# A change to a kernel

A Trainium2 kernel in Tile. Each change is traced through the code before it is run; then its result is given, and at the end why.

## The inputs

From the reference program:

~~~python
D_MODEL = 1024
BATCH = 1
SEQ = 512
DEPTH = 2
CTX_LEN = 256
GRID_W = 64
EPS = 1e-6
F_GROUPS = 4
F_GROUP_DIM = D_MODEL // 16
F_WIDTH = F_GROUPS * F_GROUP_DIM
M_HEADS = 4
M_HEAD_DIM = D_MODEL // 16
M_WIDTH = M_HEADS * M_HEAD_DIM
M_CONV_W = 3
M_CHUNK = 128
M_GATES = 2 * 2 * M_HEADS
A_HEADS = 8
A_NOPE = D_MODEL // 16
A_ROPE = D_MODEL // 32
A_V = D_MODEL // 16
A_WIDTH = A_HEADS * A_V
Q_LORA = 3 * D_MODEL // 8
KV_LORA = D_MODEL // 4
ROPE_BASE = 10000.0
Q_BLOCK = 128
D_MIX = F_WIDTH + M_WIDTH + A_WIDTH
IN_SIZES = (F_WIDTH, 2 * M_WIDTH, M_WIDTH, M_WIDTH, M_GATES, Q_LORA, KV_LORA, A_ROPE)
IN_COLS = sum(IN_SIZES)
N_EXPERTS = 16
EC_FACTOR = 2
EXPERT_FF = D_MODEL
kernel_name = "hybrid_fnet_mlstm_mla_ec_diffusion"
_drawn_inputs = setup_inputs
def setup_inputs(seed: int = 0) -> dict:
    key = jax.random.key(seed)
    ks = jax.random.split(key, 24)
    nrm = lambda k, shape, s: jax.random.normal(k, shape, jnp.float32) * s
    L, D = DEPTH, D_MODEL
    return {
        "x": nrm(ks[0], (BATCH, SEQ, D), 1.0),
        "c": nrm(ks[1], (BATCH, D), 1.0),
        "ctx": nrm(ks[2], (BATCH, CTX_LEN, D), 1.0),
        "c_ctx": nrm(ks[3], (D,), 1.0),
        "ada_w": nrm(ks[4], (L, D, 6 * D), 0.5 * D ** -0.5),
        "ada_b": nrm(ks[5], (L, 6 * D), 0.01),
        "norm1_g": 1.0 + nrm(ks[6], (L, D), 0.05),
        "norm2_g": 1.0 + nrm(ks[7], (L, D), 0.05),
        "w_in": nrm(ks[8], (L, D, IN_COLS), D ** -0.5),
        "m_conv_w": nrm(ks[9], (L, M_CONV_W, 2 * M_WIDTH), M_CONV_W ** -0.5),
        "m_conv_b": nrm(ks[10], (L, 2 * M_WIDTH), 0.01),
        "m_ib": nrm(ks[11], (L, 2, M_HEADS), 0.1),
        "m_fb": 3.0 + nrm(ks[12], (L, 2, M_HEADS), 0.5),
        "m_norm_g": 1.0 + nrm(ks[13], (L, M_WIDTH), 0.05),
        "a_qnorm_g": 1.0 + nrm(ks[14], (L, Q_LORA), 0.05),
        "a_wq_up": nrm(ks[15], (L, Q_LORA, A_HEADS * (A_NOPE + A_ROPE)), Q_LORA ** -0.5),
        "a_kvnorm_g": 1.0 + nrm(ks[16], (L, KV_LORA), 0.05),
        "a_wkv_up": nrm(ks[17], (L, KV_LORA, A_HEADS * (A_NOPE + A_V)), KV_LORA ** -0.5),
        "w_out": nrm(ks[18], (L, D_MIX, D), D_MIX ** -0.5),
        "router_w": nrm(ks[19], (L, D, N_EXPERTS), D ** -0.5),
        "e_w_gate": nrm(ks[20], (L, N_EXPERTS, D, EXPERT_FF), D ** -0.5),
        "e_w_up": nrm(ks[21], (L, N_EXPERTS, D, EXPERT_FF), D ** -0.5),
        "e_w_down": nrm(ks[22], (L, N_EXPERTS, EXPERT_FF, D), EXPERT_FF ** -0.5),
        "final_g": 1.0 + nrm(ks[23], (D,), 0.05),
    }
def setup_inputs(seed=0):
    import zlib
    import numpy as np
    out = dict(_drawn_inputs(seed))
    spreads = {}
    factors = {'ctx': 3.354,
     'ada_b': 5.25,
     'norm1_g': 4.107,
     'norm2_g': 3.535,
     'm_conv_b': 8.0,
     'm_ib': 8.0,
     'm_norm_g': 7.721,
     'a_qnorm_g': 8.0,
     'a_kvnorm_g': 8.0}
    for name, (base, spread) in spreads.items():
        noise = np.random.default_rng([zlib.crc32(name.encode()), seed]).standard_normal(out[name].shape)
        drawn = base * np.exp(spread * noise) if base else spread * noise
        out[name] = __import__('jax').numpy.asarray(drawn.astype(out[name].dtype))
    for name, factor in factors.items():
        out[name] = (out[name] * factor).astype(out[name].dtype)
    return out
~~~

## The kernel

This version passes the check below. Parts that the changes do not touch are left out, as marked.

~~~python
import math
from contextlib import ExitStack
import numpy as np
import concourse.bass as bass
import concourse.tile as tile
from concourse import mybir
F = mybir.dt.float32
R = mybir.dt.float32r
U32 = mybir.dt.uint32
AF = mybir.ActivationFunctionType
OP = mybir.AluOpType
AX = mybir.AxisListType
L = 2
D = 1024
TX = 512
TC = 256
T = TX + TC
NT = T // 128
KD = D // 128
NE = 16
CAPX = 64
CAPC = 32
CAP = CAPX + CAPC
SEGS = ((0, TX), (TX, TC))
EPS = 1e-6
BIG = 1e30
ACTS = "natural_log_exp_and_others"
V_ADAB, V_N1, V_N2, V_CW, V_CB, V_QN, V_KVN, V_MN = 0, 48, 56, 64, 76, 80, 83, 85
V_IB, V_FB, V_LAYER = 87, 88, 89
V_FG = L * V_LAYER
V_C = V_FG + 8
NV = V_C + 16
MT_MISC, MT_QK, MT_CKV, MT_CQ, MT_O = 0, 1, 5, 7, 10
NMT = 12
def _layout(a):
# ... lines 36 to 68 left out
    o["wout"] = wo.transpose(0, 3, 2, 4, 1, 5).reshape(L, 4, 128, 2048)
    wr = g["router_w"].reshape(L, KD, 128, NE).transpose(2, 0, 1, 3)
    o["wr"] = wr.reshape(128, L * KD * NE)
    o["eg"], o["eu"], o["ed"] = g["e_w_gate"], g["e_w_up"], g["e_w_down"]
    v = np.zeros((128, NV), np.float32)
    for l in range(L):
# ... lines 75 to 89 left out
    o["vec"] = v
    return {k: np.ascontiguousarray(a) for k, a in o.items()}
def _constants():
    o = {}
# ... lines 94 to 96 left out
    m = np.zeros((2, 128, 128), f32)
    m[0][s[:, None] > s[None, :]] = BIG
    m[1][s[:, None] < s[None, :]] = BIG
    o["masks"] = m.transpose(1, 0, 2).reshape(128, 256)
    cm = np.ones((40, T), f32)
    cm[:, ::128] = 0.0
    o["cmask"] = cm
    sel = np.zeros((128, 8), f32)
    for i in range(4):
        for j in range(2):
            sel[32 * i + j, j] = 1.0
    s16 = np.zeros((128, 16), f32)
    for i in range(4):
# ... lines 110 to 121 left out
    hst[64:] = np.eye(64)
    o["sel"] = np.concatenate([sel, s16, sp.reshape(128, 512), kst, hst], 1)
    rows = np.repeat(np.arange(8, dtype=f32), 64)
    colid = np.tile(np.arange(64, dtype=f32), 8)
    inv = (f32(10000.0) ** (-np.arange(8, dtype=f32) / f32(8))).astype(f32)
    ang = np.concatenate([rows[:, None] * inv, colid[:, None] * inv], -1).astype(f32)
    cs, sn = np.cos(ang).astype(f32).T, np.sin(ang).astype(f32).T
    c32 = np.concatenate([cs, cs], 0)
# ... lines 130 to 133 left out
    o["rope"] = np.concatenate([np.concatenate([one, c32, s32], 0), np.concatenate([c32, s32, one], 0)], 1)
    t = 2 * np.pi * (np.arange(512)[:, None] * np.arange(257)[None, :] % 512) / 512
    tab = np.concatenate([np.cos(t), np.sin(t)[:, 1:256]], 1) / 16.0
    o["dft"] = tab.reshape(4, 128, 512).transpose(1, 0, 2).reshape(128, 2048).astype(f32)
    j = np.arange(64)[:, None] * np.arange(64)[None, :] % 64
    c64, s64 = np.cos(2 * np.pi * j / 64), np.sin(2 * np.pi * j / 64)
    ch = np.zeros((128, 2, 3, 128))
# ... lines 141 to 145 left out
            ch[q, k, 2, q] = s64 * f
    o["ch"] = ch.reshape(128, 768).astype(f32)
    o["iota"] = np.broadcast_to(np.arange(512, dtype=f32), (128, 512))
    return {k: np.ascontiguousarray(a) for k, a in o.items()}
def weave(a, b):
    done = [False, False]
    while not all(done):
        for i, g in enumerate((a, b)):
            if not done[i]:
                try:
                    next(g)
                except StopIteration:
                    done[i] = True
VEARLY = 1
XB = 4
class _Filler:
    def __init__(self, f, layer, j):
        self.f, self.layer, self.j = f, layer, j
    def __call__(self):
        self.f(self.layer, self.j)
class _Kernel:
    def __init__(self, es, tc, io, out, dbg=None):
        self.es, self.tc, self.nc, self.io, self.out = es, tc, tc.nc, io, out
        self.dbg = dbg or {}
        self.nscr = 0
        nc = self.nc
        sb = self.sb = self.pool("sb", 1)
        self.ps = es.enter_context(tc.tile_pool(name="ps", bufs=2, space=bass.MemoryType.PSUM))
        self.dram = es.enter_context(tc.tile_pool(name="dram", bufs=1, space=bass.MemoryType.DRAM))
        nc.scalar.preload_act_table_set(ACTS)
        self.ring = self.pool("ring", 1)
        self.XT = {}
        self.vec = sb.tile([128, NV], F, name="vec")
        nc.sync.dma_start(self.vec, io["vec"])
        self.ident = sb.tile([128, 128], F, name="ident")
        nc.sync.dma_start(self.ident, io["ident"])
        self.sel = sb.tile([128, 728], F, name="sel")
        nc.sync.dma_start(self.sel, io["sel"])
        self.iota = sb.tile([128, 512], F, name="iota")
        self.ones = sb.tile([128, 128], F, name="ones")
        nc.vector.memset(self.ones, 1.0)
        nc.sync.dma_start(self.iota, io["iota"])
        self.mod = [[sb.tile([128, 2, 2], F, name=f"mod{l}_{j}") for j in range(24)] for l in range(L)]
        self.cs = sb.tile([128, KD, 32], F, name="cs")
        self.fillers = []
        self.sq = {}
    def pool(self, name, bufs, **kw):
        return self.es.enter_context(self.tc.tile_pool(name=name, bufs=bufs, **kw))
    def big(self):
        return self.ps.tile([128, 1024], F, name="big", tag="big", bufs=3)
    def small(self):
        return self.ps.tile([128, 512], F, name="sm", tag="sm", bufs=2)
    def dump(self, name, ap):
        if name in self.dbg:
            self.nc.sync.dma_start(self.dbg[name], ap)
    def mm(self, out, a, b, start, stop):
        self.nc.tensor.matmul(out, a, b, start=start, stop=stop)
    def tr(self, out, in_):
        p = in_.shape[0]
        self.nc.tensor.transpose(out, in_, self.ident[:p, :p])
    def low(self, out, x, h, eng=None):
        (eng or self.nc.vector).tensor_tensor(out=out, in0=x, in1=h.bitcast(F), op=OP.subtract)
    def copy(self, out, x):
        self.nc.scalar.activation(out, x, AF.Copy)
    def vslice(self, l, off, n=1):
        b = l * V_LAYER + off
        return self.vec[:, b:b + n]
    def newton(self, r, v, t):
        nc = self.nc
        nc.vector.scalar_tensor_tensor(t, r, -0.5, r, op0=OP.mult, op1=OP.mult)
        nc.vector.tensor_tensor(out=t, in0=t, in1=v, op=OP.mult)
        nc.vector.scalar_tensor_tensor(r, t, 1.5, r, op0=OP.add, op1=OP.mult)
    def rstd(self, r, v, t):
        nc = self.nc
        nc.scalar.activation(t, v, AF.Ln)
        nc.scalar.activation(r, t, AF.Exp, scale=-0.5)
        self.newton(r, v, t)
    def log_sigmoid(self, out, x):
        nc = self.nc
        nc.scalar.activation(out, x, AF.Abs)
        nc.scalar.activation(out, out, AF.Exp, scale=-1.0)
        nc.scalar.activation(out, out, AF.Ln, bias=1.0)
        nc.vector.scalar_tensor_tensor(out, x, 0.0, out, op0=OP.min, op1=OP.subtract)
    def place(self, i, dt=F):
        return self.sb.tile([128, XB, T], dt, name=f"X{i}", tag=f"X{i}", bufs=1)
    def load_x(self, i, src, w=slice(0, T)):
        x = self.place(i)
        for k in range(XB):
            self.XT[i * XB + k] = x[:, k]
            self.nc.sync.dma_start(x[:, k, w], src[i * XB + k, :, w])
    def scratch(self):
        self.nscr += 1
        return self.ring.tile([128, 1024], R, name="scr", tag=("wH", "wL")[self.nscr % 2], bufs=2)[:, 0:T].bitcast(F)
    def slot(self, dt=F, name="s3"):
        return self.s3.tile([128, T], dt, name=name, tag="s3", bufs=self.nslot)
    def square(self, m, x, w, scratch, eng=None):
        nc = self.nc
        eng = eng or nc.gpsimd
        sq = scratch()
        nc.scalar.activation(sq[:, w], x[:, w], AF.Square)
        s = self.sq.get(w.start, []) if m else []
        if len(s) > 1:
            eng.tensor_tensor(out=s[0][:, w], in0=s[0][:, w], in1=s[1][:, w], op=OP.add)
        self.sq[w.start] = s[0:1] + [sq]
    def rstd_cols(self, nt, dim):
        nc = self.nc
        ps = self.small()
        ends = sorted(self.sq) + [128 * nt]
        for a, b in zip(ends, ends[1:]):
            x, y = self.sq.pop(a)
            nc.vector.tensor_tensor(out=x[:, a:b], in0=x[:, a:b], in1=y[:, a:b], op=OP.add)
            for t in range(a // 128, b // 128):
                self.mm(ps[:, 2 * t:2 * t + 2], x[:, t * 128:(t + 1) * 128], self.ones[:, 0:2], True, True)
        c = self.sb.tile([128, 3, NT], F, name="rc", tag="rc", bufs=2)
        v, u, r = (c[:, i, 0:nt] for i in range(3))
        nc.vector.tensor_scalar(v, ps[:, 0:2 * nt:2], 1.0 / dim, EPS, op0=OP.mult, op1=OP.add)
        self.rstd(r, v, u)
        return r
    def spread(self, r, nt):
        ps = self.big()
        for t in range(nt):
            d = self.sb.tile([128, 128], F, name="dg", tag="dg", bufs=3)
            self.nc.vector.tensor_scalar(d, self.ident, r[:, t:t + 1], None, op0=OP.mult)
            self.mm(ps[:, t * 128:(t + 1) * 128], self.ones, d, True, True)
        return ps
    def halves(self, x, w, name="hl"):
        h, lo = self.slot(R, name + "H"), self.slot(R, name + "L")
        self.copy(h[:, w], x[:, w])
        self.low(lo[:, w], x[:, w], h[:, w])
        return h, lo
    def piece(self, src, n=2048, pool=None):
        raw = (pool or self.ring).tile([128, 2048], F, name="raw", tag="raw", bufs=4 if pool else 2)
        self.nc.sync.dma_start(raw[:, :n], src)
        return raw
    def split(self, raw, eng=None, pool=None):
        n = raw.shape[1]
        h, lo = ((pool or self.ring).tile([128, 1024], R, name=t, tag=t, bufs=2) for t in ("wH", "wL"))
        self.copy(h[:, :n], raw)
        self.low(lo[:, :n], raw, h[:, :n], eng)
        return h[:, :n], lo[:, :n]
    def fill(self, n=1):
        for _ in range(n):
            if self.fillers:
                self.fillers.pop(0)()
    def mm3(self, ps, w, h, segs, ks):
        (wh, wl), (hh, hl) = w, h
        for i, k in enumerate(ks):
            f, e = i == 0, i == len(ks) - 1
            for a, n in segs:
                self.mm(ps[:, a:a + n], wh(k), hh(k, a, n), f, False)
                self.mm(ps[:, a:a + n], wh(k), hl(k, a, n), False, False)
            for a, n in segs:
                self.mm(ps[:, a:a + n], wl(k), hh(k, a, n), False, e)
    def conditioning(self):
        nc = self.nc
        c = self.vec[:, V_C:V_C + 16].rearrange("p (k s) -> p k s", s=2)
        nc.vector.memset(self.cs.rearrange("p a b -> p (a b)"), 0.0)
        cs = self.cs[:, :, 0:2]
        nc.scalar.activation(cs, c, AF.Exp, scale=-1.0)
        nc.vector.tensor_scalar(cs, cs, 1.0, None, op0=OP.add)
        nc.vector.reciprocal(cs, cs)
        nc.vector.tensor_tensor(out=cs, in0=cs, in1=c, op=OP.mult)
    def ada(self, l, j, pool=None):
        nc = self.nc
        raw = self.piece(self.io["ada"][l, j], pool=pool)
        ps = self.small()
        for i in range(2):
            for g in range(4):
                k = 2 * g + i
                self.mm(ps[32 * g:32 * g + 32, 0:256], self.cs[:, k, :], raw[:, k * 256:(k + 1) * 256], i == 0, i == 1)
        row = self.sb.tile([128, 256], F, name="arow", tag="arow", bufs=2)
        self.copy(row, ps[:, 0:256])
# ... lines 318 to 324 left out
    def md(self, l, b, s):
        return self.mod[l][b // 2][:, b % 2, s:s + 1]
    def gain(self, l, which, p):
        nc = self.nc
        x = self.mod[l][4 + 12 * which + p]
        g = self.vslice(l, (V_N2 if which else V_N1) + 2 * p, 2)
        nc.vector.tensor_scalar(x, x, 1.0, None, op0=OP.add)
        nc.vector.tensor_tensor(out=x, in0=x, in1=g.unsqueeze(2).to_broadcast([128, 2, 2]), op=OP.mult)
    def attention(self, l):
        nc, io, tc = self.nc, self.io, self.tc
        ctxout = l < L - 1
        segs = SEGS if ctxout else SEGS[:1]
        hi = T if ctxout else TX
        nt = NT if ctxout else 4
        w = slice(0, hi)
        full = slice(0, T)
        with ExitStack() as es:
            P = lambda name, bufs=1, **kw: es.enter_context(tc.tile_pool(name=f"{name}{l}", bufs=bufs, **kw))
# ... lines 343 to 350 left out
            else:
                home = self.dram.tile([KD, 128, T], F, name=f"home{l}")
# ... lines 353 to 359 left out
            if l == 0:
                win[0] = self.piece(io["win"][l, 0])
                with tc.tile_pool(name="ada0", bufs=1, side="right") as ap:
# ... lines 363 to 367 left out
            mp = esr.enter_context(tc.tile_pool(name=f"mp{l}", bufs=1, side="right"))
            masks = mp.tile([128, 2, 128], F, name="masks")
# ... lines 370 to 386 left out
            def group(mt, sg):
                if mt // 2 not in win:
                    win.clear()
                    win[mt // 2] = self.piece(io["win"][l, mt // 2])
                wh, wl = self.split(win[mt // 2][:, 1024 * (mt % 2):1024 * (mt % 2) + 1024], nc.gpsimd)
                self.fill()
                ps = self.big()
                self.mm3(ps, (lambda k: wh[:, k * 128:(k + 1) * 128], lambda k: wl[:, k * 128:(k + 1) * 128]), hh, sg, list(range(KD)))
                return ps
# ... lines 396 to 433 left out
            va = mp.tile([128, NT, 4, 65], F, name="va")
# ... lines 435 to 437 left out
                def ckv(m):
                    ps = group(MT_CKV + m, SEGS)
                    ckvT.append(self.slot(name="ckvT"))
                    self.copy(ckvT[m], ps[:, 0:T])
                def cq(m):
                    ps = group(MT_CQ + m, segs)
                    cqT.append(self.slot(name="cqT"))
                    self.copy(cqT[m][:, w], ps[:, w])
                def gate(m):
                    ps = group(MT_O + m, segs)
                    self.log_sigmoid(so[m][:, w], ps[:, w])
                    nc.scalar.activation(so[m][:, w], so[m][:, w], AF.Exp)
# ... lines 450 to 461 left out
                def putf(t, ps):
                    self.copy(fH[t // 3][:, t % 3], ps)
                    self.low(fL[t // 3][:, t % 3], ps, fH[t // 3][:, t % 3])
# ... lines 465 to 474 left out
            def chain():
                yield from self.mlstm_rows(l, mp, gi, gf)
                yield from self.mlstm(l, mp, qk, va, masks, nt)
# ... lines 478 to 482 left out
            P = lambda name: self.em.enter_context(tc.tile_pool(name=f"{name}{l}", bufs=1, side="right"))
# ... lines 484 to 487 left out
            def done(m):
                self.square(m, self.XT[m], w, self.slot)
                self.route_block(l, m, segs)
# ... lines 491 to 506 left out
    def mlstm_rows(self, l, mp, gi, gf):
# ... lines 508 to 519 left out
        M = rw("M")
        m = mp.tile([40, 8], F, name="m")
# ... lines 522 to 527 left out
        G = [self.slot(name=f"G{d}") for d in range(2)]
        for d in range(2):
            nc.gpsimd.memset(G[d], 0.0)
        Mt = rw("Mt")
        def put(dst, q, src, scale=None):
            o = dst[0][q:q + 8, :]
            q2 = q if dst[1] is not dst[0] else 32
            for x, y in ((o[:, TX:T], src[0:8, 0:TC]), (o[:, 0:TX], src[0:8, TC:T]), (dst[1][q2:q2 + 8, 0:T][:, ::-1], src[32:40, :])):
                if scale is None:
                    nc.vector.tensor_copy(x, y)
                else:
                    nc.scalar.activation(x, y, AF.Exp, scale=scale)
        yield
        put([Mt, Mt], 0, M)
        Md = self.dram.tile([8, T], F, name=f"Md{l}")
# ... lines 543 to 545 left out
        last = ch(M)[:, :, 127:128].to_broadcast([40, NT, 128])
# ... lines 547 to 558 left out
        ar = mp.tile([40, 8], F, name="ar")
        nc.vector.tensor_tensor(out=ar[:, 0:NT], in0=m[:, 0:NT], in1=ch(M)[:, :, 127], op=OP.subtract)
        nc.scalar.activation(ar[:, 0:NT], ar[:, 0:NT], AF.Exp)
        ps = self.small()
        for i in range(4):
            self.mm(ps[:, i * 8:i * 8 + NT], self.sel[0:40, 24 + 128 * i:24 + 128 * (i + 1)], ar[:, 0:NT], True, True)
        ast = mp.tile([128, 4, 8], F, name="ast")
        nc.vector.tensor_copy(ast[:, :, 0:NT], ps[:, 0:32].rearrange("p (a b) -> p a b", b=8)[:, :, 0:NT])
        GT = mp.tile([128, NT, 2, 4, 4], F, name="GT")
# ... lines 568 to 575 left out
    def mlstm(self, l, mp, qk, va, masks, nt):
# ... lines 577 to 580 left out
        C = mp.tile([128, 2, NT, 2, 130], F, name="C")
        nc.gpsimd.memset(C.rearrange("p a b c d -> p (a b c d)"), 0.0)
        for j in range(NT - 1):
            for d in range(2):
                t = order[d][j]
                kw = mp.tile([128, 4, 64], F, name="kw", tag="kw", bufs=3)
# ... lines 587 to 602 left out
        for t in range(nt):
            sl = slice(t * 128, (t + 1) * 128)
            S = self.big()
# ... lines 606 to 609 left out
            for d in range(2):
                j = order[d].index(t)
                mb = mp.tile([128, 4, 128], F, name="mb", tag="mb", bufs=2)
# ... lines 613 to 616 left out
                E = mp.tile([128, 512], F, name="E", tag="E", bufs=2)
# ... lines 618 to 627 left out
                nm = mp.tile([128, 4, 65], F, name="nm", tag="nm", bufs=2)
                nc.vector.tensor_tensor(out=nm, in0=v4(ps[:, 512:772]), in1=col(t, d, 1).unsqueeze(2).to_broadcast([128, 4, 65]), op=OP.mult)
                nc.vector.tensor_tensor(out=nm, in0=nm, in1=v4(ps[:, 0:260]), op=OP.add)
                dn = mp.tile([128, 4], F, name="dn", tag="dn", bufs=2)
# ... lines 632 to 642 left out
    def mlstm_end(self, l, mp, so, y, nt, w):
        nc, hs = self.nc, self.hs
        ss = mp.tile([128, 3, NT * 4], F, name="ss")
        for t in range(nt):
            sq = mp.tile([128, 4, 64], F, name="sq", tag="kw", bufs=3)
# ... lines 648 to 662 left out
        nc, io = self.nc, self.io
        raw = self.piece(io["ch"], T)
# ... lines 665 to 707 left out
    def latents(self, l, src, off, w, dim):
        for k, x in enumerate(src):
            self.square(k, x, w, self.slot, self.nc.vector)
        r = self.spread(self.rstd_cols(w.stop // 128, dim), w.stop // 128)
        yield
        out = []
        for i, x in enumerate(src):
            self.nc.vector.scalar_tensor_tensor(x[:, w], x[:, w], self.vslice(l, off + i), r[:, w], op0=OP.mult, op1=OP.mult)
            out.append(self.halves(x, w, "n"))
        yield
        return out
    def rotary_keys(self, krr):
        nc = self.nc
        rk = self.slot(name="rk")
        nc.sync.dma_start(rk[64:128, :], self.io["rope"][64:128, 0:T])
        nc.vector.tensor_tensor(out=krr[64:128, :], in0=krr[64:128, :], in1=rk[64:128, :], op=OP.mult)
        ps = self.big()
        for a, n in SEGS:
            self.mm(ps[:, a:a + n], self.sel[64:128, 536:664], krr[64:128, a:a + n], True, True)
        return self.halves(ps, slice(0, T), "kr")
    def values(self, l, nkv):
        wh, wl = self.split(self.piece(self.io["wkv"][l][:, 0:1024], 1024)[:, 0:1024])
# ... lines 730 to 744 left out
    def mla(self, l, y, segs, w, nt, home):
        nc, io, tc = self.nc, self.io, self.tc
        scale = 96.0 ** -0.5
        nq, nkv, kr = self.lat
        with tc.tile_pool(name=f"ma{l}", bufs=1, side="right") as wp:
            rope = wp.tile([128, 2, T], F, name="rope")
# ... lines 751 to 782 left out
            def keys(blk):
                return (0, SEGS) if blk < 2 else (TX, SEGS[1:])
            def scores(hd, blk, i):
# ... lines 786 to 793 left out
                st = wp.tile([128, 4], F, name="st", tag="st", bufs=8)
# ... lines 795 to 801 left out
            def turn(hd, blk, i, pr):
                k0, _ = keys(blk)
                kn = (T - k0) // 128
                if i == 0:
                    pts[hd, blk] = [wp.tile([128, 6, 256], R, name="pt", tag="pt", bufs=4) for _ in range(2)]
                pt = pts[hd, blk]
                ps = self.big()
                for k in range(kn):
                    self.tr(ps[:, k * 128:(k + 1) * 128], pr[:, k0 + k * 128:k0 + (k + 1) * 128])
                pv = ps[:, 0:kn * 128].rearrange("p (a b) -> p a b", b=128)
                o = slice(i * 128, (i + 1) * 128)
                self.copy(pt[0][:, 0:kn, o], pv)
                self.low(pt[1][:, 0:kn, o], pv, pt[0][:, 0:kn, o])
            def values(hd, blk):
# ... lines 816 to 820 left out
                for k in range(kn):
                    v = vHL[hd // XB][:, hd % XB, k0 // 128 + k, :]
                    self.mm(ps, v, pt[0][:, k, :], k == 0, False)
                    self.mm(ps, v, pt[1][:, k, :], False, k == kn - 1)
                hv = wp.tile([64, 256], F, name="hv", tag="hv", bufs=2)
                self.copy(hv, ps[64:128, :])
                nc.vector.tensor_tensor(out=yr[p][64 * h:64 * h + 64, blk * 256:blk * 256 + 256], in0=ps[0:64, :], in1=hv, op=OP.add)
            units = [(hd, blk, i) for hd in range(8) for blk in range(nt // 2) for i in range(2)]
            LAG = 5
            probs = {}
            prep(0)
            for n in range(len(units) + LAG + 1):
                if n < len(units):
                    u = units[n]
                    probs[n] = scores(*u)
                    if u[1:] == (0, 1) and u[0] < 7:
                        prep(u[0] + 1)
                m = n - LAG
                if 0 <= m < len(units):
                    turn(*units[m], probs.pop(m))
                m = n - LAG - 1
                if 0 <= m < len(units) and units[m][2] == 1:
                    values(*units[m][:2])
                    if units[m][1] == nt // 2 - 1:
# ... lines 845 to 849 left out
            for k, x in enumerate(y[0:4] + [yr[p] for p in range(4)]):
                y[k] = self.halves(x, w, "y")
    def route_begin(self, l, segs):
        nc, mo = self.nc, self.mo
        wr = self.slot(name="wr")[:, 0:KD * NE].rearrange("p (k e) -> p k e", k=KD)
        nc.sync.dma_start(wr.rearrange("p k e -> p (k e)"), self.io["wr"][:, l * KD * NE:(l + 1) * KD * NE])
        ws = self.slot(name="ws")[:, 0:256].rearrange("p (k s e) -> p k s e", k=KD, s=2)
        wg = self.slot(name="wg")[:, 0:512].rearrange("p (k s e) -> p k s e", k=KD, s=2)
        nc.gpsimd.memset(wg, 0.0)
        for p in range(KD // 2):
            for s in range(len(segs)):
                q = slice(2 * p, 2 * p + 2)
                for o, j in ((ws[:, q, s, :], 12), (wg[:, q, s, 0:NE], 16)):
                    nc.vector.tensor_tensor(out=o, in0=wr[:, q, :], in1=self.mod[l][j + p][:, :, s:s + 1].to_broadcast([128, 2, NE]), op=OP.mult)
        self.wg, self.lsh = wg, []
        for s in range(len(segs)):
            ps = self.small()
            for k in range(KD):
                self.mm(ps[:, 0:NE], self.ones, ws[:, k, s, :], k == 0, k == KD - 1)
            self.lsh.append(mo.tile([128, NE], F, name=f"lsh{s}"))
            self.copy(self.lsh[s], ps[:, 0:NE])
        self.hsh = []
        for s in range(len(segs)):
            for i in range(2):
                ps = self.small()
                for k in range(4):
                    d = self.sb.tile([128, 128], F, name="dg", tag="dg", bufs=3)
                    nc.gpsimd.tensor_scalar(d, self.ident, self.md(l, 24 + 4 * i + k, s), 1.0, op0=OP.mult, op1=OP.mult)
                    self.mm(ps[:, k * 128:(k + 1) * 128], self.ones, d, True, True)
                self.hsh.append(self.slot(name="hsh")[:, 0:512])
                self.copy(self.hsh[-1], ps)
    def route_block(self, l, m, segs):
        x = self.slot(name="xg")
        for s, (a, n) in enumerate(segs):
            self.nc.scalar.activation(x[:, a:a + n], self.XT[m][:, a:a + n], AF.Copy, scale=self.md(l, 32 + m, s))
        self.xg.append(x)
        if m % 4 == 3:
            if m == 3:
                self.lps = self.big()
            for g in range(4):
                k = m - 3 + g
                for s, (a, n) in enumerate(segs):
                    self.mm(self.lps[32 * g:32 * g + 32, a:a + n], self.wg[:, k, s, :], self.XT[k][:, a:a + n], m == 3, m == KD - 1)
    def route_end(self, l, segs):
        nc, mo = self.nc, self.mo
        ctxout = len(segs) > 1
        nt = (segs[-1][0] + segs[-1][1]) // 128
        w = slice(0, 128 * nt)
        lg = self.slot(name="lg")
        self.copy(lg[:, w], self.lps[:, w])
        r = self.rstd_cols(nt, D)
        ps = self.small()
        for t in range(nt):
            self.mm(ps[:, t * NE:(t + 1) * NE], lg[:, t * 128:(t + 1) * 128], self.sel[:, 8:24], True, True)
        lv = ps[:, 0:nt * NE].rearrange("p (t e) -> p t e", e=NE)
        sm = mo.tile([128, 3, NT], F, name="sm")
        af = mo.tile([128, NT, NE], F, name="af")
        bc = lambda x: x.unsqueeze(2).to_broadcast([128, nt, NE])
        nc.vector.tensor_tensor(out=af[:, 0:nt], in0=lv, in1=bc(r), op=OP.mult)
        for s, (a, n) in enumerate(segs):
            t = slice(a // 128, (a + n) // 128)
            nc.vector.tensor_tensor(out=af[:, t], in0=af[:, t], in1=self.lsh[s].unsqueeze(1).to_broadcast([128, n // 128, NE]), op=OP.add)
        nc.vector.tensor_reduce(out=sm[:, 0, 0:nt], in_=af[:, 0:nt], axis=AX.X, op=OP.max)
        nc.vector.tensor_tensor(out=af[:, 0:nt], in0=af[:, 0:nt], in1=bc(sm[:, 0, 0:nt]), op=OP.subtract)
        nc.scalar.activation(af[:, 0:nt], af[:, 0:nt], AF.Exp)
        nc.vector.tensor_reduce(out=sm[:, 1, 0:nt], in_=af[:, 0:nt], axis=AX.X, op=OP.add)
        nc.vector.reciprocal(sm[:, 2, 0:nt], sm[:, 1, 0:nt])
        afp = mo.tile([128, 2, 96], F, name="afp")
        nc.gpsimd.memset(afp, -1.0)
        for u in range(2):
            av = afp[:, u, 0:16 * nt].rearrange("p (q e) -> p q e", e=32)[:, :, 0:NE]
            nc.vector.tensor_tensor(out=av, in0=af[:, u:nt:2], in1=sm[:, 2, u:nt:2].unsqueeze(2).to_broadcast([128, nt // 2, NE]), op=OP.mult)
        ps = self.small()
        for u in range(2):
            self.tr(ps[0:96, u * 128:(u + 1) * 128], afp[:, u, :])
        A = self.slot(name="A")[0:96, 0:256]
        nc.vector.tensor_copy(A, ps[0:96, 0:256])
        self.hd = self.dram.tile([nt * 128, D], F, name=f"hd{l}")
        for t in range(nt):
            ps = self.big()
            sl = slice(t * 128, (t + 1) * 128)
            for k in range(KD):
                self.tr(ps[:, k * 128:(k + 1) * 128], self.xg[k][:, sl])
            for i in range(2):
                h = self.slot(name="ht")[:, 0:512]
                sh, p = self.hsh[(0 if t < TX // 128 else 2) + i], ps[:, 512 * i:512 * i + 512]
                if t == 0:
                    nc.vector.scalar_tensor_tensor(h, p, r[:, t:t + 1], sh, op0=OP.mult, op1=OP.add)
                else:
                    nc.scalar.activation(h, p, AF.Copy, scale=r[:, t:t + 1])
                    nc.gpsimd.tensor_tensor(out=h, in0=h, in1=sh, op=OP.add)
                nc.sync.dma_start(self.hd[sl, 512 * i:512 * i + 512], h)
        val = mo.tile([96, CAPX], F, name="val")
        idx = mo.tile([96, CAPX], U32, name="idx")
        for j in range(CAPX // 8):
            c = slice(8 * j, 8 * j + 8)
            nc.vector.max(out=val[:, c], in_=A)
            nc.vector.max_index(out=idx[:, c], in_max=val[:, c], in_values=A)
            if j < CAPX // 8 - 1:
                nc.vector.match_replace(out=A, in_to_replace=val[:, c], in_values=A, imm_value=-1.0)
        fx = mo.tile([96, CAPX], F, name="fx")
        nc.vector.tensor_copy(fx, idx)
        mv = mo.tile([NE, 4, CAPX], F, name="mv")
        nc.vector.tensor_copy(mv[:, 0, :], val[32:48, :][:, ::-1])
        nc.vector.tensor_scalar(mv[:, 1, :], fx[32:48, :][:, ::-1], 256.0, None, op0=OP.add)
        nc.vector.tensor_tensor(out=mv[:, 2, :], in0=val[0:16, :], in1=mv[:, 0, :], op=OP.is_ge)
        nc.vector.tensor_tensor(out=mv[:, 3, :], in0=fx[0:16, :], in1=mv[:, 1, :], op=OP.subtract)
        nc.vector.tensor_tensor(out=mv[:, 3, :], in0=mv[:, 3, :], in1=mv[:, 2, :], op=OP.mult)
        nc.vector.tensor_tensor(out=fx[0:16, :], in0=mv[:, 3, :], in1=mv[:, 1, :], op=OP.add)
        nc.vector.tensor_tensor(out=val[0:16, :], in0=val[0:16, :], in1=mv[:, 0, :], op=OP.max)
        ps = self.small()
        self.tr(ps[0:64, 0:96], val)
        self.tr(ps[0:64, 96:192], fx)
        gw = mo.tile([CAP, NE], F, name="gw")
        gx = mo.tile([CAP, NE], U32, name="gx")
        ix = mo.tile([128, NE // 2], F, name="ix")
        ic = mo.tile([128, NE // 4], F, name="ic")
        nc.vector.tensor_copy(gx[0:64, :], ps[0:64, 96:112])
        if ctxout:
            nc.vector.tensor_scalar(gx[64:96, :], ps[0:32, 160:176], float(TX), None, op0=OP.add)
        nc.vector.tensor_copy(gw[0:64, :], ps[0:64, 0:16])
        for q in range(2):
            nc.vector.tensor_copy(ix[64 * q:64 * q + 64, :], ps[0:64, 96 + q:112:2])
        if ctxout:
            nc.vector.tensor_copy(gw[64:96, :], ps[0:32, 64:80])
            for q in range(4):
                nc.vector.tensor_copy(ic[32 * q:32 * q + 32, :], ps[0:32, 160 + q:176:4])
        self.routed = gw, gx, ix, ic
    def prefetch(self, l):
        i = self.npre
        self.npre += 1
        wn, e, k = self.plan[i]
        pool = ([self.er] * 4 + [self.ring] * 2 + [self.ring2] * 2)[i % 8]
        raw = pool.tile([128, 2048], F, name="raw", tag="raw", bufs=4 if pool is self.er else 2)
        if 6 <= i < 10:
            self.nc.gpsimd.tensor_copy(raw[0:1, 0:1], self.first[0:1, 0:1])
        self.nc.sync.dma_start(raw.rearrange("p (k n) -> p k n", k=2), self.io[wn][l, e, k * 128:(k + 2) * 128, :].rearrange("(k p) n -> p k n", p=128))
        self.raws.append(raw)
    def moe(self, l):
        nc, io, tc = self.nc, self.io, self.tc
        ctxout = l < L - 1
        segs = SEGS if ctxout else SEGS[:1]
        cap = CAP if ctxout else CAPX
        w = slice(0, T if ctxout else TX)
        nt = NT if ctxout else 4
        hd = self.hd
        gw, gx, ix, ic = self.routed
        with ExitStack() as es:
            P = lambda name, **kw: es.enter_context(tc.tile_pool(name=f"{name}{l}", bufs=1, **kw))
            self.ring2 = P("ring2")
            ep = P("ep")
            def gather(e):
                xe = ep.tile([CAP, D], F, name="xe", tag="xe", bufs=2)
                nc.gpsimd.indirect_dma_start(out=xe[0:cap, :], out_offset=None, in_=hd[:, :], in_offset=bass.IndirectOffsetOnAxis(ap=gx[0:cap, e:e + 1], axis=0))
                return xe
            def turn(src, name):
                h, lo = (ep.tile([128, KD, CAP], R, name=name + x, tag=name + x, bufs=2) for x in "HL")
                for i in range(2):
                    ps = self.small()
                    for k in range(4):
                        c = (4 * i + k) * 128
                        self.tr(ps[:, k * 128:k * 128 + cap], src[0:cap, c:c + 128])
                    pv = ps.rearrange("p (k c) -> p k c", c=128)[:, :, 0:cap]
                    ks = slice(4 * i, 4 * i + 4)
                    self.copy(h[:, ks, 0:cap], pv)
                    self.low(lo[:, ks, 0:cap], pv, h[:, ks, 0:cap])
                return h, lo
            def product(wname, e, x, mid=None):
                xh, xl = x
                ps = self.big()
                halves = (slice(0, 512), slice(512, 1024))
                ws = {}
                def term(t, k, i, f, z):
                    for c in halves:
                        self.mm(ps[0:cap, c], t[:, k, 0:cap], ws[k][i][:, c], f, z)
                for k in range(KD):
                    if k % 2 == 0:
                        raw = self.raws.pop(0)
                        if self.npre < len(self.plan):
                            self.prefetch(l)
                    self.nsplit += 1
                    wh, wl = self.split(raw[:, k % 2 * 1024:k % 2 * 1024 + 1024], nc.gpsimd if k in (2, 5) or self.nsplit <= 2 else None, (self.ring, self.ring2)[self.nsplit // 2 % 2])
                    ws[k] = wh, wl
                    term(xh, k, 0, k == 0, False)
                    if k > 0:
                        for j in ((0, 1) if k == 1 else (k,)):
                            term(xl, j, 0, False, False)
                        term(xh, k - 1, 1, False, False)
                    if k == KD - 1:
                        term(xh, k, 1, False, True)
                    if k == KD - 4 and mid:
                        mid()
                return ps
            def hidden(pg, pu, last):
                sg = ep.tile([CAP, D], F, name="sg", tag="sg", bufs=1)
                silu = nc.scalar.activation(sg[0:cap, :], pg[0:cap, :], AF.Silu)
                if last:
                    with tc.issue_after(silu.ins):
                        nc.scalar.preload_act_table_set(ACTS)
                nc.vector.tensor_tensor(out=sg[0:cap, :], in0=sg[0:cap, :], in1=pu[0:cap, :], op=OP.mult)
                return sg
            def scatter(tok, sel, s, last):
                a, n = SEGS[s]
                for m in range(KD):
                    ps = self.small()[:, 0:n]
                    c = slice(m * 128, (m + 1) * 128)
                    self.mm(ps, tok[0][:, c], sel, True, False)
                    self.mm(ps, tok[1][:, c], sel, False, True)
                    x = self.XT[m][:, a:a + n]
                    nc.vector.scalar_tensor_tensor(x, ps, self.md(l, 40 + m, s), x, op0=OP.mult, op1=OP.add)
                    if last:
                        self.square(m, self.XT[m], slice(a, a + n), self.scratch)
                if last and s == len(segs) - 1:
                    self.rc = self.rstd_cols(nt, D)
            yt = [None, None]
            def collect(e, ps):
                for s in range(len(segs)):
                    rows, per = (slice(0, 64), 2) if s == 0 else (slice(64, 96), 4)
                    size = rows.stop - rows.start
                    q = e % per
                    if q == 0:
                        yt[s] = [ep.tile([128, D], R, name=f"y{s}", tag=f"y{s}{i}", bufs=2 if s == 0 else 1) for i in range(2)]
                    h, lo = yt[s]
                    o = slice(size * q, size * (q + 1))
                    nc.scalar.activation(h[o, :], ps[rows, :], AF.Copy, scale=gw[rows, e:e + 1])
                    nc.vector.scalar_tensor_tensor(lo[o, :], ps[rows, :], gw[rows, e:e + 1], h[o, :].bitcast(F), op0=OP.mult, op1=OP.subtract)
                    if q == per - 1:
                        n = SEGS[s][1]
                        oh = ep.tile([128, 512], R, name="oh", tag="oh", bufs=1)
                        nc.vector.tensor_scalar(oh[:, 0:n], self.iota[:, 0:n], (ix, ic)[s][:, e // per:e // per + 1], None, op0=OP.is_equal)
                        scatter((h, lo), oh[:, 0:n], s, e == NE - 1)
            self.first = gather(0)
            x = turn(self.first, "x")
            xe = {1: gather(1)}
            for _ in range(2):
                self.prefetch(l)
            nx = {}
            def turnx(e):
                if e < NE:
                    nx["x"] = turn(xe.pop(e), "x")
                    if e + 1 < NE:
                        xe[e + 1] = gather(e + 1)
            def turnh(sg):
                nx["h"] = turn(sg, "h")
            pg = product("eg", 0, x)
            for e in range(NE):
                sg = hidden(pg, product("eu", e, x, lambda: turnx(e + 1)), e == NE - 1)
                if e + 1 < NE:
                    x = nx["x"]
                    pg = product("eg", e + 1, x, lambda: turnh(sg))
                else:
                    turnh(sg)
                collect(e, product("ed", e, nx["h"]))
    def finish(self):
        nc, tc = self.nc, self.tc
        w = slice(0, TX)
        with tc.tile_pool(name="fin", bufs=1) as fp:
            for k in range(KD):
                nc.scalar.activation(self.XT[k][:, w], self.XT[k][:, w], AF.Copy, scale=self.vec[:, V_FG + k:V_FG + k + 1])
            for t in range(TX // 128):
                ps = self.big()
                sl = slice(t * 128, (t + 1) * 128)
                for k in range(KD):
                    self.tr(ps[:, k * 128:(k + 1) * 128], self.XT[k][:, sl])
                y = fp.tile([128, D], F, name="y", tag="y", bufs=4)
                for i in range(2):
                    c = slice(512 * i, 512 * i + 512)
                    if i == 0:
                        nc.scalar.activation(y[:, c], ps[:, c], AF.Copy, scale=self.rc[:, t:t + 1])
                    else:
                        nc.vector.tensor_scalar(y[:, c], ps[:, c], self.rc[:, t:t + 1], None, op0=OP.mult)
                    nc.sync.dma_start(self.out[sl, c], y[:, c])
    def build(self):
        self.plan = [(n, e, k) for e, n in [(0, "eg")] + [x for e in range(NE) for x in ((e, "eu"), (e + 1, "eg"), (e, "ed")) if x[0] < NE] for k in range(0, KD, 2)]
        self.raws, self.nsplit, self.ring2 = [], 0, None
        for l in range(L):
            with ExitStack() as self.em:
                self.attention(l)
                self.moe(l)
        self.finish()
def kernel(**inputs):
    import concourse.bacc as bacc
    from concourse.bass_utils import run_bass_kernel_spmd
    arrays = {**_layout(inputs), **_constants()}
    nc = bacc.Bacc("TRN2", target_bir_lowering=False, num_devices=1)
    io = {k: nc.dram_tensor(f"in_{k}", a.shape, F, kind="ExternalInput").ap() for k, a in arrays.items()}
    out = nc.dram_tensor("out_y", (TX, D), F, kind="ExternalOutput").ap()
    with tile.TileContext(nc) as tc:
        with ExitStack() as es:
            _Kernel(es, tc, io, out).build()
    r = run_bass_kernel_spmd(nc, [{f"in_{k}": a for k, a in arrays.items()}], core_ids=[0])
    return np.ascontiguousarray(np.asarray(r.results[0]["out_y"]).reshape(1, TX, D))
~~~

## The check

Each version is built for the chip and then run in the instruction-level simulator with its race detector on. The run must end, and the outputs must be finite and agree with the reference within bounds. A version can fail by a data race, a semaphore race, a deadlock, NaN or inf, wrong values, a read of memory that it has not written, or a refusal by the build. The simulator fills memory that was never written with NaN and refuses most reads of bytes that still belong to an earlier tile. Tile gives a tile its slot at its first write; tiles of one tag take their slots in the order in which the code first writes them, while other ready work may be reordered; a deadlock over slots is found when the kernel is built.

## Change 1, to the kernel above

~~~diff
--- before.py
+++ after.py
@@ -158,6 +158,7 @@
                     done[i] = True
 VEARLY = 1
 XB = 4
+HALVES = (slice(0, 512), slice(512, 1024))
 class _Filler:
     def __init__(self, f, layer, j):
         self.f, self.layer, self.j = f, layer, j
@@ -978,12 +979,13 @@
     def prefetch(self, l):
         i = self.npre
         self.npre += 1
-        wn, e, k = self.plan[i]
+        wn, e, k, c = self.plan[i]
+        nk = 2048 // (c.stop - c.start)
         pool = ([self.er] * 4 + [self.ring] * 2 + [self.ring2] * 2)[i % 8]
         raw = pool.tile([128, 2048], F, name="raw", tag="raw", bufs=4 if pool is self.er else 2)
         if 6 <= i < 10:
             self.nc.gpsimd.tensor_copy(raw[0:1, 0:1], self.first[0:1, 0:1])
-        self.nc.sync.dma_start(raw.rearrange("p (k n) -> p k n", k=2), self.io[wn][l, e, k * 128:(k + 2) * 128, :].rearrange("(k p) n -> p k n", p=128))
+        self.nc.sync.dma_start(raw.rearrange("p (k n) -> p k n", k=nk), self.io[wn][l, e, k * 128:(k + nk) * 128, c].rearrange("(k p) n -> p k n", p=128))
         self.raws.append(raw)
     def moe(self, l):
         nc, io, tc = self.nc, self.io, self.tc
@@ -1014,22 +1016,42 @@
                     self.copy(h[:, ks, 0:cap], pv)
                     self.low(lo[:, ks, 0:cap], pv, h[:, ks, 0:cap])
                 return h, lo
+            def parts(raw, k):
+                self.nsplit += 1
+                return self.split(raw[:, k % 2 * 1024:k % 2 * 1024 + 1024], nc.gpsimd if k in (2, 5) or self.nsplit <= 2 else None, (self.ring, self.ring2)[self.nsplit // 2 % 2])
+            def product_by_halves(x, after):
+                xh, xl = x
+                ps = self.big()
+                late = []
+                for i in range(8):
+                    if i % 2 == 0:
+                        raw = self.raws.pop(0)
+                    wh, wl = parts(raw, i)
+                    now, then = [], []
+                    for j in range(2):
+                        k = 2 * (i % 4) + j
+                        f = slice(512 * j, 512 * j + 512)
+                        now.append((xh, k, wh[:, f], k == 0, False))
+                        (now if i else then).append((xl, k, wh[:, f], False, False))
+                        then.append((xh, k, wl[:, f], False, k == KD - 1))
+                    for c, terms in ((HALVES[i // 4], now), (HALVES[max(i - 1, 0) // 4], late), (HALVES[1], then if i == 7 else [])):
+                        for t, k, m, f, z in terms:
+                            self.mm(ps[0:cap, c], t[:, k, 0:cap], m, f, z)
+                    late = then
+                    after(i, ps)
             def product(wname, e, x, mid=None):
                 xh, xl = x
                 ps = self.big()
-                halves = (slice(0, 512), slice(512, 1024))
                 ws = {}
                 def term(t, k, i, f, z):
-                    for c in halves:
+                    for c in HALVES:
                         self.mm(ps[0:cap, c], t[:, k, 0:cap], ws[k][i][:, c], f, z)
                 for k in range(KD):
                     if k % 2 == 0:
                         raw = self.raws.pop(0)
                         if self.npre < len(self.plan):
                             self.prefetch(l)
-                    self.nsplit += 1
-                    wh, wl = self.split(raw[:, k % 2 * 1024:k % 2 * 1024 + 1024], nc.gpsimd if k in (2, 5) or self.nsplit <= 2 else None, (self.ring, self.ring2)[self.nsplit // 2 % 2])
-                    ws[k] = wh, wl
+                    ws[k] = parts(raw, k)
                     term(xh, k, 0, k == 0, False)
                     if k > 0:
                         for j in ((0, 1) if k == 1 else (k,)):
@@ -1048,36 +1070,52 @@
                         nc.scalar.preload_act_table_set(ACTS)
                 nc.vector.tensor_tensor(out=sg[0:cap, :], in0=sg[0:cap, :], in1=pu[0:cap, :], op=OP.mult)
                 return sg
-            def scatter(tok, sel, s, last):
+            def scatter(s, sel, ms, last=False):
                 a, n = SEGS[s]
-                for m in range(KD):
+                for m in ms:
                     ps = self.small()[:, 0:n]
                     c = slice(m * 128, (m + 1) * 128)
-                    self.mm(ps, tok[0][:, c], sel, True, False)
-                    self.mm(ps, tok[1][:, c], sel, False, True)
+                    self.mm(ps, yt[s][0][:, c], sel, True, False)
+                    self.mm(ps, yt[s][1][:, c], sel, False, True)
                     x = self.XT[m][:, a:a + n]
                     nc.vector.scalar_tensor_tensor(x, ps, self.md(l, 40 + m, s), x, op0=OP.mult, op1=OP.add)
                     if last:
-                        self.square(m, self.XT[m], slice(a, a + n), self.scratch)
-                if last and s == len(segs) - 1:
-                    self.rc = self.rstd_cols(nt, D)
+                        self.square(m, self.XT[m], slice(a, a + n), lambda: self.er.tile([128, 2048], F, name="sq", tag="raw", bufs=4)[:, 0:T])
             yt = [None, None]
-            def collect(e, ps):
-                for s in range(len(segs)):
-                    rows, per = (slice(0, 64), 2) if s == 0 else (slice(64, 96), 4)
-                    size = rows.stop - rows.start
+            kinds = ((0, slice(0, 64), 2), (1, slice(64, 96), 4))[:len(segs)]
+            def weigh(e, ps, c):
+                for s, rows, per in kinds:
                     q = e % per
-                    if q == 0:
+                    if q == 0 and c.start == 0:
                         yt[s] = [ep.tile([128, D], R, name=f"y{s}", tag=f"y{s}{i}", bufs=2 if s == 0 else 1) for i in range(2)]
                     h, lo = yt[s]
+                    size = rows.stop - rows.start
                     o = slice(size * q, size * (q + 1))
-                    nc.scalar.activation(h[o, :], ps[rows, :], AF.Copy, scale=gw[rows, e:e + 1])
-                    nc.vector.scalar_tensor_tensor(lo[o, :], ps[rows, :], gw[rows, e:e + 1], h[o, :].bitcast(F), op0=OP.mult, op1=OP.subtract)
-                    if q == per - 1:
-                        n = SEGS[s][1]
-                        oh = ep.tile([128, 512], R, name="oh", tag="oh", bufs=1)
-                        nc.vector.tensor_scalar(oh[:, 0:n], self.iota[:, 0:n], (ix, ic)[s][:, e // per:e // per + 1], None, op0=OP.is_equal)
-                        scatter((h, lo), oh[:, 0:n], s, e == NE - 1)
+                    nc.scalar.activation(h[o, c], ps[rows, c], AF.Copy, scale=gw[rows, e:e + 1])
+                    nc.vector.scalar_tensor_tensor(lo[o, c], ps[rows, c], gw[rows, e:e + 1], h[o, c].bitcast(F), op0=OP.mult, op1=OP.subtract)
+            def onehot(e, s, per):
+                n = SEGS[s][1]
+                oh = ep.tile([128, 512], R, name="oh", tag="oh", bufs=2)[:, 0:n]
+                nc.vector.tensor_scalar(oh, self.iota[:, 0:n], (ix, ic)[s][:, e // per:e // per + 1], None, op0=OP.is_equal)
+                return oh
+            def collect(e, ps):
+                weigh(e, ps, slice(0, D))
+                for s, rows, per in kinds:
+                    if e % per == per - 1:
+                        scatter(s, onehot(e, s, per), range(KD))
+            def collect_last(i, ps):
+                e = NE - 1
+                if i == 5:
+                    weigh(e, ps, HALVES[0])
+                    self.oh = [onehot(e, s, per) for s, _, per in kinds]
+                elif i >= 6:
+                    for s, _, _ in kinds:
+                        scatter(s, self.oh[s], range(2 * i - 12, 2 * i - 10), True)
+                if i == 7:
+                    weigh(e, ps, HALVES[1])
+                    for s, _, _ in kinds:
+                        scatter(s, self.oh[s], range(4, 8), True)
+                    self.rc = self.rstd_cols(nt, D)
             self.first = gather(0)
             x = turn(self.first, "x")
             xe = {1: gather(1)}
@@ -1099,7 +1137,10 @@
                     pg = product("eg", e + 1, x, lambda: turnh(sg))
                 else:
                     turnh(sg)
-                collect(e, product("ed", e, nx["h"]))
+                if e + 1 < NE:
+                    collect(e, product("ed", e, nx["h"]))
+                else:
+                    product_by_halves(nx["h"], collect_last)
     def finish(self):
         nc, tc = self.nc, self.tc
         w = slice(0, TX)
@@ -1120,7 +1161,8 @@
                         nc.vector.tensor_scalar(y[:, c], ps[:, c], self.rc[:, t:t + 1], None, op0=OP.mult)
                     nc.sync.dma_start(self.out[sl, c], y[:, c])
     def build(self):
-        self.plan = [(n, e, k) for e, n in [(0, "eg")] + [x for e in range(NE) for x in ((e, "eu"), (e + 1, "eg"), (e, "ed")) if x[0] < NE] for k in range(0, KD, 2)]
+        self.plan = [(n, e, k, slice(0, D)) for e, n in [(0, "eg")] + [x for e in range(NE) for x in ((e, "eu"), (e + 1, "eg"), (e, "ed")) if x[0] < NE] for k in range(0, KD, 2)][:-4]
+        self.plan += [("ed", NE - 1, k, c) for c in HALVES for k in range(0, KD, 4)]
         self.raws, self.nsplit, self.ring2 = [], 0, None
         for l in range(L):
             with ExitStack() as self.em:
~~~

### Trace

1. The diff, hunk by hunk.
   - `HALVES` becomes a module global holding two column slices of 512.
   - `prefetch` unpacks four fields. `nk = 2048 // (c.stop - c.start)` shapes the DMA view of `raw`.
   - `parts` takes over the split and the `nsplit` count. `product_by_halves` is new: one `big` tile (two banks) and tags wH/wL. `product` uses `HALVES` and `parts`.
   - `scatter` takes `(s, sel, ms, last)` and reads `yt[s]`. The squares of the last expert move from `self.scratch` (ring wH/wL) to `self.er`, tag `raw`, bufs 4.
   - `collect` splits into `weigh`, `onehot` (tag `oh`, bufs 1 to 2), `collect` and `collect_last`.
   - The loop uses `product_by_halves` for e = 15. `build` replaces the last four plan entries.

2. Plan. The pair list for e = 15 is `(15,"eu")`, then `(16,"eg")` which the filter drops, then `(15,"ed")`. So `[:-4]` removes exactly ed/15 with k = 0, 2, 4, 6. The added entries are (k=0, half 0), (4, half 0), (0, half 1), (4, half 1). The length stays 48·4 = 192. For c = 0:1024, nk = 2, the old transfer. For a half, nk = 4: `raw` viewed as [128, 4, 512], source rows k·128 to (k+4)·128 by 512 columns, rearranged to the same shape. With k = 4 the rows end at 1024, in bounds. All 2048 columns of `raw` are written.

3. Does `product_by_halves` have its four raws, given that it never calls `prefetch`? The start of `npre` is in left-out lines. The pool cycle (four er, two ring, two ring2) and the two `prefetch` calls after `ring2` opens point to six before and two in `moe`: eight ahead. Then after 184 pops `npre` is 192. The 47 earlier products pop 188, leaving entries 188 to 191. Even a smaller lead would only matter if it were under four, and `product` pops four with a refill each. Those four sit at i%8 = 4, 5, 6, 7: ring, ring, ring2, ring2.

4. Indexing of the halves product. `parts(raw, i)` takes columns `i % 2 * 1024`: two blocks of 512.
   - i=0: raw 188, blocks k = 0, 1. i=1: k = 2, 3. i=2: raw 189, k = 4, 5. i=3: k = 6, 7. i=4 to 7 repeat for half 1.
   - The formula `k = 2 * (i % 4) + j` gives the same k values, and `wh[:, f]` with f = 512j picks block j. The match holds on every trip.

5. Terms. i=0: `now` = xh·wh for k=0 (start) and k=1; `then` = xl·wh and xh·wl for both, run as `late` at i=1 into `HALVES[0]`. i=3: `then` ends with (xh, 7, wl, stop). i=4: `now` goes to `HALVES[1]`, with start at k=0 and xl·wh already in `now` because i is nonzero; `late` goes to `HALVES[max(3,0)//4]` = half 0 and closes bank 0. i=7: `now`, `late` of i=6, then `then` into half 1, stop last. Every k gets xh·wh, xl·wh and xh·wl once in each half. The shadowed names `k` and `f` are reassigned before use; `i` is not shadowed. The two groups sit in different 2 KiB banks, so the start on bank 1 clears no bits of bank 0 (PSUM page of the Trainium skill: the zero region is one bank).

6. Are split tiles still live when `late` reads them? At step i the terms use tiles of i and i−1 only. Pools alternate every two splits with two buffers each, and `product` has the same span through `xh, k - 1, 1`. A third split in one pool comes well after the last use of the first.

7. When is bank 0 read? `weigh(e, ps, HALVES[0])` comes at i=5, after the stop traced at i=4. PE is then writing bank 1. The skill's collision rule is per bank and quadrant, so readers of bank 0 do not meet those writes. Half 1 is weighed at i=7 after the `then` terms, because `after(i, ps)` follows the loop over groups.

8. `weigh` at e=15: s=0 has q=1, so `yt[0]` is the pair made at e=14 with `slice(0, D)`, whose start is 0. s=1 has q=3, its pair made at e=12. Rows 0:64 go to 64:128 and 64:96 to 96:128, as before. Each half writes columns c of `h` and `lo` before the scatters: at i=6 and 7, m = 0, 1 and 2, 3 read columns under 512; m = 4..7 read after half 1 is weighed. All eight m are covered once per segment.

9. One-hots. At i=5 `self.oh` holds one entry in layer 1 and two in layer 0, indexed by s. Both live until the last scatter, and bufs=2 holds both. Columns 7 of `ix` and 3 of `ic` exist. Earlier one-hots have their readers earlier in program order, so they release.

10. The squares in er. Last raws in er are entries 184 to 187, the eu weights of e=15, consumed before this product, so all four slots come free. Layer 0 first writes: A0, A1 (segment 0), B0, B1 (segment 1), filling four slots. A2 is then written at i=7. Does it deadlock? In `square` the activation on the new tile precedes the add `s[0] += s[1]` in the code. That add reads only A0 and A1, needs nothing from A2, and sits on GpSimd; as ready work it may be scheduled ahead. It is A1's last access, so A1 releases and A2 takes the slot.

11. Further on: A3 needs a slot freed, as by the add A0 += A2, again ready. B2 needs one freed, as by B0 += B1. Later trips repeat this: two accumulators plus two pending tiles is exactly four, and one pending tile can always be folded. At the end `rstd_cols` pops keys 0 and 512, each with two tiles. Only columns a:a+n of each square are written, and `x[:, a:b]` reads exactly those. In layer 1 only three tiles are needed at once.

12. Could PSUM close the circle? The scatter tiles of tag `sm` release at the `scalar_tensor_tensor`, which does not depend on the squares. `product_by_halves` already holds its `big` tile. So the chain add → slot → activation has no edge back.

13. Accumulation key: `self.sq.get(w.start, []) if m else []` is keyed by 0 or 512, so interleaving the segments does not mix them, and m=0 restarts each. `er` must outlive the sum; `prefetch` uses it during `moe`, and `rstd_cols` is called inside `collect_last`.

14. Space grows by 2048 bytes for the second `oh`. ep: 8192 + 12288 + 12288 + 4096 + 16384 + 8192 + 4096 = 65536. ring, ring2 and er: 3·32768 = 98304. Visible sb tiles with X come to about 37700, and the visible mo tiles to about 3400. The sum is near 205000 of about 212,800 bytes, about 8 KB spare. Left-out tiles may add some, so this is a small residual risk, though the increase itself is small.

15. Operands: matmuls get R with R and F with F as before; `oh` keeps dtype R on write; `sq` is F, matching `ones`. The table preload after the last Silu still precedes the Copy and Square work that follows through data, and the changed code adds no function outside the earlier set.

16. Weighing. No wrong index, missing term or unwritten read was found. The riskiest new access is the write of A2 into er's fully occupied `raw` slots; it is closed by `eng.tensor_tensor(out=s[0][:, w], in0=s[0][:, w], in1=s[1][:, w], op=OP.add)`, which is ready without A2 and frees A1. Second is the 2 KiB growth. The forecast is a pass, with slot deadlock or lack of space as the remaining doubts.

Verdict before the run: it passes the check (chance of passing: 86 in 100).

### Result

The version passed the check.

## Why change 1 passed

A near version deadlocked:

~~~text
DeadlockException: Deadlock detected!
Tile raw_11077 (needed by I-11078, InstDMACopy from kernel.py::279) is waiting for a slot of tag 'raw' (without tag= or offset=, a tile's tag is its name) of pool 'ring' (bufs=2); all of that tag's slots are held by raw_10989, raw_10995.
Tile wL_10768 (needed by I-10770, InstTensorTensor from kernel.py::208) is waiting for a slot of tag 'wL' (without tag= or offset=, a tile's tag is its name) of pool 'ring' (bufs=2); all of that tag's slots are held by scr_10747, scr_10759.
[cut]
~~~

From that version to this one:

~~~diff
--- before.py
+++ after.py
@@ -1081,5 +1081,5 @@
                     nc.vector.scalar_tensor_tensor(x, ps, self.md(l, 40 + m, s), x, op0=OP.mult, op1=OP.add)
                     if last:
-                        self.square(m, self.XT[m], slice(a, a + n), self.scratch)
+                        self.square(m, self.XT[m], slice(a, a + n), lambda: self.er.tile([128, 2048], F, name="sq", tag="raw", bufs=4)[:, 0:T])
             yt = [None, None]
             kinds = ((0, slice(0, 64), 2), (1, slice(64, 96), 4))[:len(segs)]
~~~

The place most likely to break is where the last expert's squares live. `collect_last` runs from inside `product_by_halves`, so squares for m = 0 and 1 are written at i=6, while the split of i=7 is still to come. In layer 0 two of those squares are running sums, one per segment, and are held until `rstd_cols`.

The near version took them from `self.scratch`, which alternates the ring's tags wH and wL. The order A0, A1, B0, B1 puts both sums in one tag. The message shows `wL_10768` waiting for pool 'ring', with both slots held by `scr_10747` and `scr_10759`, likely A0 and B0. The waiting instruction, an InstTensorTensor, is likely the `low` of the i=7 split: `nsplit` is then 384, which selects `self.ring`. That split feeds the second half of the product, its weighing, squares 4 to 7 and `rstd_cols`, the only release of the sums. That closes the circle.

The line `lambda: self.er.tile([128, 2048], F, name="sq", tag="raw", bufs=4)[:, 0:T]` moves the squares to slots whose last weights, entries 184 to 187, are already consumed. Two sums and two pending squares fit the four slots, and each fold frees one.

The rule, from the message and the check's text: a tile waits while every slot of its tag is held.

On a chip. No chip run of this version is shown, and a pass in the simulator leaves that open.

The trace in hindsight. The forecast was right. Steps 10 and 11 decided it: they count four squares against four er slots and show that the add of A0 and A1 frees a slot without A2. The pass settles the doubts about that cycle and about space. 

The trace has a gap. Step 6 checks the split tiles alone and never asks what the squares would have held in wH and wL, which is what the near version's message shows.

Step 3's lead of eight raws rests on left-out lines, as does part of step 14's space sum.

To carry over. When a consumer is moved inside a loop that still allocates, list the tiles it holds into the later trips and check that their tag still has the slots that the remaining trips need, counting slots for the case with the most running sums.
